# A change to a kernel

A Trainium2 kernel in Tile for eight cores. Each change is traced through the code before it is run; then its result is given, and at the end why.

## The inputs

From the reference program:

~~~python
D_MODEL = 1024
BATCH = 1
SEQ = 2048
DEPTH = 1
GRID_W = 64
CTX_LEN = 256
M_HEADS = 4
M_HEAD_DIM = D_MODEL // M_HEADS
M_WIDTH = M_HEADS * M_HEAD_DIM
P_GROUPS = 4
P_WIDTH = D_MODEL // 2
P_GROUP_DIM = P_WIDTH // P_GROUPS
POOL_WINDOWS = (2, 4, 8, 16)
CHUNK = 128
N_DIR = 2
N_GATE_COLS = N_DIR * 2 * M_HEADS
N_BRANCH = 2
IN_SIZES = (M_WIDTH, M_WIDTH, M_WIDTH, M_WIDTH, M_WIDTH, N_GATE_COLS, P_WIDTH, P_WIDTH, N_BRANCH * D_MODEL)
IN_WIDTH = sum(IN_SIZES)
EPS = 1e-6
M_INIT = -1e30
kernel_name = 'hybrid_mlstm_pool_flow_block'
_drawn_inputs = setup_float32
def setup_float32(seed: int = 0) -> dict:
    key = jax.random.key(0)
    ks = jax.random.split(key, 20)
    def nrm(k, shape, s):
        return jax.random.normal(k, shape, jnp.float32) * s
    i_b = nrm(ks[8], (DEPTH, N_DIR, 1, M_HEADS), 0.1)
    f_b = jnp.linspace(3.0, 6.0, M_HEADS, dtype=jnp.float32) + nrm(ks[9], (DEPTH, N_DIR, 1, M_HEADS), 0.1)
    return {
        'x': nrm(ks[0], (BATCH, SEQ, D_MODEL), 1.0),
        'c': nrm(ks[1], (BATCH, D_MODEL), 1.0),
        'ctx': nrm(ks[2], (BATCH, CTX_LEN, D_MODEL), 1.0),
        'c_ctx': nrm(ks[3], (D_MODEL,), 1.0),
        'norm_w': 1.0 + nrm(ks[4], (DEPTH, D_MODEL), 0.02),
        'ada_w': nrm(ks[5], (DEPTH, D_MODEL, 3 * D_MODEL), 0.5 * D_MODEL ** -0.5),
        'ada_b': nrm(ks[6], (DEPTH, 3 * D_MODEL), 0.01),
        'in_w': nrm(ks[7], (DEPTH, D_MODEL, IN_WIDTH), D_MODEL ** -0.5),
        'gate_b': jnp.concatenate([i_b, f_b], axis=2).reshape(DEPTH, N_GATE_COLS),
        'head_norm_w': 1.0 + nrm(ks[10], (DEPTH, M_WIDTH), 0.02),
        'pool_w': nrm(ks[11], (DEPTH, P_GROUPS, P_GROUP_DIM, P_GROUP_DIM), P_GROUP_DIM ** -0.5),
        'pool_scale': 1.0 + nrm(ks[12], (DEPTH, P_WIDTH), 0.1),
        'branch_m_w': nrm(ks[13], (DEPTH, M_WIDTH, D_MODEL), M_WIDTH ** -0.5),
        'branch_p_w': nrm(ks[14], (DEPTH, P_WIDTH, D_MODEL), P_WIDTH ** -0.5),
        'out_w': nrm(ks[15], (DEPTH, D_MODEL, D_MODEL), D_MODEL ** -0.5),
        'final_norm_w': 1.0 + nrm(ks[16], (D_MODEL,), 0.02),
    }
def setup_float32(seed=0):
    import zlib
    import numpy as np
    out = dict(_drawn_inputs(seed))
    spreads = {}
    factors = {'ctx': 22.337,
     'c_ctx': 39.923,
     'norm_w': 8.0,
     'ada_b': 8.0,
     'head_norm_w': 64.0,
     'pool_scale': 5.643,
     'final_norm_w': 8.224}
    for name, (base, spread) in spreads.items():
        noise = np.random.default_rng([zlib.crc32(name.encode()), seed]).standard_normal(out[name].shape)
        drawn = base * np.exp(spread * noise) if base else spread * noise
        out[name] = __import__('jax').numpy.asarray(drawn.astype(out[name].dtype))
    for name, factor in factors.items():
        out[name] = (out[name] * factor).astype(out[name].dtype)
    return out
def setup_inputs():
    return {k: jnp.asarray(v).astype(jnp.bfloat16) for k, v in setup_float32(0).items()}
~~~

## The kernel

This version passes the check below. Parts that the changes do not touch are left out, as marked.

~~~python
import numpy as np
import ml_dtypes
import concourse.bass as bass
import concourse.tile as tile
from concourse import mybir
from concourse.libnrt import PhysicalAddress, get_dma_mask_from_physical, logical_to_physical_core_id
from concourse.kernels.custom_comms.mesh import (
    tile_mesh_allgather_device,
    tile_mesh_alltoall_device,
)
F32 = mybir.dt.float32
BF = mybir.dt.bfloat16
HF = mybir.dt.float16
LOG512 = 9 * 0.6931471805599453
ACT = mybir.ActivationFunctionType
OP = mybir.AluOpType
CORES = ("core_a", "core_b", "hbm")
GROUPS = [list(range(8))]
POOL_W = (2, 4, 8, 16)
SHARED = dict(
    xr="xin", mg="xin", mT="xin", os="xs", xs="xs", m1="xs", junk="xin",
    ev="wa", to="wa", gz="wa", pm="xin", mx="wa", tz="wa", pw="wa", num="wa", hh="xs", y="xs", dg="wa", jk="junk",
)
BUFS = dict(xin=3, xs=3, wa=5, C=3, ss=6)
NEG = -1e30
EPS = 1e-6
def input_shard_spec():
    return {
        "ada_w": (None, None, CORES),
        "ada_b": (None, CORES),
    }
def _window(q, w, n):
    return max(q - w // 2, 0), min(q + w - w // 2, n)
def _pool_tables():
    col = np.zeros((8, 128, 2, 128), np.float32)
    cnt = np.zeros((8, 128, 16), np.float32)
    for r in range(8):
        s, w = r % 2, POOL_W[r // 2]
        def place(half, local):
            return local if half == 0 else 2047 - local
        for kind, half in ((0, s), (1, 1 - s)):
            for p in range(128):
                c = place(half, p) % 64
                r2 = p // 64 if kind == 0 else 1 - p // 64
                for c2 in range(64):
                    lo, hi = _window(place(s, c2) % 64, w, 64)
                    if lo <= c < hi:
                        col[r, p, kind, 64 * r2 + c2] = 1.0 / (hi - lo)
        for q in range(16):
            lo, hi = _window(place(s, 64 * q) // 64, w, 32)
            cnt[r, :, q] = 1.0 / (hi - lo)
    return col.reshape(8, 128, 256), cnt
def kernel(tc, ins, outs):
    nc = tc.nc
    V, S, G, T, SP = nc.vector, nc.scalar, nc.gpsimd, nc.tensor, nc.sync
    bf = ml_dtypes.bfloat16
    eye = np.eye(128, dtype=np.float32)
    rev = slice(None, None, -1)
    col_t, cnt_t = _pool_tables()
    table = np.zeros((8, 128, 656), np.float32)
    for r in range(8):
        half = [
            eye.astype(bf).view(np.uint16), eye[::-1].astype(bf).view(np.uint16), (-eye).astype(bf).view(np.uint16),
            eye.astype(np.float16).view(np.uint16), eye[::-1].astype(np.float16).view(np.uint16),
            (eye if r % 2 == 0 else eye[::-1]).astype(np.float16).view(np.uint16),
        ]
        packed = np.ascontiguousarray(np.concatenate(half, axis=1)).view(np.float32)
        table[r, :, 0:384] = packed
        table[r, :, 384:512] = eye
        table[r, :, 512:640] = np.ascontiguousarray(col_t[r].astype(bf)).view(np.float32)
        table[r, :, 640:656] = cnt_t[r]
    d_tab = nc.inline_tensor(np.ascontiguousarray(table.reshape(1024, 656).view(np.int32)), name="c_tab")
    x, ctx = ins["x"], ins["ctx"]
    in_w = ins["in_w"][0].rearrange("(k p) c -> p k c", p=128)
    vpid = V.partition_id()
    vs = V.snap(vpid % 2)
    vh = V.snap(vpid // 2)
    partner = V.snap(vh * 2 + (1 - vs))
    with (
        tc.sbuf_pool(name="per", bufs=1) as per,
        tc.sbuf_pool(name="wk", bufs=2) as wk,
        tc.tile_pool(name="dr", bufs=1, space=bass.MemoryType.DRAM) as dr,
# ... lines 83 to 88 left out
    ):
        def P(shape, dt, name, tag=None):
            return per.tile(shape, dt, name=name, tag=tag or name)
        def W_(shape, dt, name, bufs=2):
            tag = SHARED.get(name, name)
            return wk.tile(shape, dt, name=name, tag=tag, bufs=BUFS.get(tag, bufs))
        def MM(shape=(128, 512)):
            return pmm.tile(list(shape), F32, name="mm", tag="mm")
        def TR(dt=BF):
            return ptr.tile([128, 8, 128], dt, name="tr", tag="tr")
        def SM(shape, dt=F32):
            return psm.tile(list(shape), dt, name="sm", tag="sm")
        nhalf = P([128, 1], F32, "nhalf")
        V.memset(nhalf[:], -0.5)
        def rsqrt(t, eps):
            V.tensor_scalar(t[:], t[:], eps, None, OP.add)
            return G.tensor_tensor(t[:], t[:], nhalf[:], OP.pow)
        wrm = P([128, 512], BF, "wrm", tag="tz0")
        V.memset(wrm[:], 0.5)
        def keep_warm(n):
            m = MM()
            for i in range(n):
                T.matmul(m[:], wrm[:, 0:128], wrm[:], start=i == 0, stop=i == n - 1)
# ... lines 112 to 116 left out
        S.dma_start(out=vecs[0:8, :], in_=ins["c"][0, :].rearrange("(k p) -> k p", p=128))
        SP.dma_start(out=ada[:, 0:4, :], in_=ada_w[:, 0:4, :])
        S.dma_start(out=vecs[8:16, :], in_=ins["c_ctx"][:].rearrange("(k p) -> k p", p=128))
        warm = P([128, 1], F32, "warm")
        S.activation(warm[:], nhalf[:], ACT.Tanh)
        SP.dma_start(out=ada[:, 4:8, :], in_=ada_w[:, 4:8, :])
        pid = SP.partition_id()
        s_ = SP.snap(pid % 2)
        h_ = SP.snap(pid // 2)
        S.dma_start(out=vecs[16:19, :], in_=ins["ada_b"][0, :].rearrange("(k p) -> k p", p=128))
        S.dma_start(out=vecs[19:27, :], in_=ins["norm_w"][0, :].rearrange("(k p) -> k p", p=128))
        tab = P([128, 384], I32, "tab")
        SP.dma_start(out=tab[:, 0:64], in_=d_tab[bass.ds(pid * 128, 128), 0:64])
        cbv = tab[:, 0:192].bitcast(BF)
        ident, exch, negi = cbv[:, 0:128], cbv[:, 128:256], cbv[:, 256:384]
        chv = tab[:, 192:384].bitcast(HF)
        identh, exchh, perm = chv[:, 0:128], chv[:, 128:256], chv[:, 256:384]
        xT = P([128, 8, 1024], HF, "xT", tag="t16")
        cT = P([128, 8, 256], HF, "cT", tag="t4")
        fT = P([128, 8, 256], HF, "fT")
        xraw = P([128, 8, 1024], BF, "xraw", tag="cb16")
        wqp = P([128, 8, 528], BF, "wqp", tag="t8q")
        gbb = P([128, 16], BF, "gbb")
        wkv = P([128, 8, 512], BF, "wkv", tag="t8a")
        for i in range(8):
            SP.dma_start(out=xraw[:, i, :], in_=x[0, bass.ds(s_ * (1920 - 256 * i) + 128 * i, 128), :])
            if i == 3:
                SP.dma_start(out=tab[:, 64:384], in_=d_tab[bass.ds(pid * 128, 128), 64:384])
                SP.dma_start(out=gbb[:], in_=ins["gate_b"][0, :].partition_broadcast(128))
                SP.dma_start(out=wqp[:, :, 384:400], in_=in_w[:, :, 5120:5136])
                SP.dma_start(out=wqp[:, :, 256:384], in_=in_w[:, :, bass.ds(h_ * 128 + 5136, 128)])
                SP.dma_start(out=wkv[:, :, 0:256], in_=in_w[:, :, bass.ds(h_ * 256 + 1024, 256)])
                SP.dma_start(out=wkv[:, :, 256:512], in_=in_w[:, :, bass.ds(h_ * 256 + 2048, 256)])
        vec2 = P([3, 128], BF, "vec2")
        SP.dma_start(out=vec2[0:2, :], in_=ins["head_norm_w"][0, bass.ds(h_ * 256, 256)].rearrange("(k p) -> k p", p=128))
        SP.dma_start(out=vec2[2:3, :], in_=ins["pool_scale"][0:1, bass.ds(h_ * 128, 128)])
        th = P([16, 128], F32, "th")
        S.activation(th[:], vecs[0:16, :], ACT.Tanh, scale=0.5)
        V.scalar_tensor_tensor(vecs[0:16, :], th[:], 1.0, vecs[0:16, :], OP.add, OP.mult)
        vps = SM([128, 16], BF)
        T.transpose(vps[:], vecs[0:16, :], ident[0:16, 0:16])
        sT = P([128, 16], BF, "sT")
        V.tensor_copy(sT[:], vps[:])
        vps = SM([128, 27], BF)
        T.transpose(vps[:], vecs[0:27, :], ident[0:27, 0:27])
        vT = P([128, 30], F32, "vT")
        V.tensor_copy(vT[:, 0:27], vps[:])
# ... lines 164 to 169 left out
        for b in range(3):
            V.tensor_scalar(mod[:, 2 * b : 2 * b + 2], mps[:, 2 * b : 2 * b + 2], 0.5, vT[:, 16 + b : 17 + b], OP.mult, OP.add)
        craw = P([128, 2, 1024], BF, "craw", tag="t8n")
        mall = P([128, 8, 6], F32, "mall")
        tile_mesh_allgather_device(tc, mall[:], mod[:], "R p f -> S p R f", replica_groups=GROUPS)
        mv = mall[:].rearrange("p r f -> p (r f)").rearrange("p (b v) -> p b v", v=2)
        for j in range(2):
            SP.dma_start(out=craw[:, j, :], in_=ctx[0, bass.ds(s_ * (128 - 256 * j) + 128 * j, 128), :])
        tabf = P([128, 272], I32, "tabf")
        SP.dma_start(out=tabf[:], in_=d_tab[bass.ds(pid * 128, 128), 384:656])
        eyef = tabf[:, 0:128].bitcast(F32)
        colf = tabf[:, 128:256].bitcast(BF)
        rcnt = tabf[:, 256:272].bitcast(F32)
        SP.dma_start(out=wqp[:, :, 0:256], in_=in_w[:, :, bass.ds(h_ * 256, 256)])
        xfin = []
        for i in range(2):
            t = P([128, 1024], BF, f"xf{i}")
            SP.dma_start(out=t[:], in_=x[0, bass.ds(pid * 128 if i == 0 else 1920 - pid * 128, 128), :])
            xfin.append(t)
        SP.dma_start(out=wqp[:, :, 400:528], in_=in_w[:, :, bass.ds(h_ * 128 + 5648, 128)])
        woz = P([128, 8, 512], BF, "woz", tag="t8w")
        SP.dma_start(out=woz[:, :, 0:256], in_=in_w[:, :, bass.ds(h_ * 256 + 3072, 256)])
        SP.dma_start(out=woz[:, :, 256:512], in_=in_w[:, :, bass.ds(h_ * 256 + 4096, 256)])
        plw = P([128, 128], BF, "plw")
        SP.dma_start(out=plw[:], in_=ins["pool_w"][0].rearrange("g c d -> (g c) d")[bass.ds(h_ * 128, 128), :])
        last_pow = [None]
        def nt_pair(name):
            return P([128, 2], F32, name)
        def nt_square(src, ss, on_act):
            junk = W_([128, 1024], BF, "junk")
            if on_act:
                S.activation(junk[:], src, ACT.Square, accum_out=ss)
            else:
                V.scalar_tensor_tensor(junk[:], src, 1.0, src, OP.mult, OP.mult, accum_out=ss)
        def nt_root(ss):
            if last_pow[0] is None:
                G.tensor_scalar(ss[:], ss[:], 1024 * EPS, None, OP.add)
            else:
                with tc.issue_after(last_pow[0].ins):
                    G.tensor_scalar(ss[:], ss[:], 1024 * EPS, None, OP.add)
            last_pow[0] = G.tensor_tensor(ss[:], ss[:], nhalf[:].to_broadcast([128, 2]), OP.pow)
        def nt_mul(src, ss):
            xs = W_([128, 1024], HF, "xs")
            V.tensor_scalar(xs[:], src, ss, 32.0, OP.mult, OP.mult)
            return xs
        def nt_scale(src, ss, pm, mm=False, xs=None):
            xs = nt_mul(src, ss) if xs is None else xs
            tp = pmm.tile([128, 8, 128], HF, name="mm", tag="mm") if mm else TR(HF)
            for k in range(8):
                T.transpose(tp[:, k, :], xs[:, k * 128 : k * 128 + 128], pm)
            return tp
        def nt_out(tp, dst, i, on_act):
            (S.copy if on_act else V.tensor_copy)(dst[:, :, i * 128 : i * 128 + 128], tp[:])
        jobs = [(xraw[:, i, :], xT, i) for i in range(8)] + [(craw[:, j, :], cT, j) for j in range(2)]
        ssp = [nt_pair(f"ssp{n}") for n in range(6)]
        tps = {}
        aff = P([128, 2, 8], F32, "aff")
        def affine(dst, v, sl, split):
            for k in range(8):
                o = dst[:, k, sl]
                if split and k >= 6 and dst is xT:
                    G.tensor_scalar(o, o, aff[:, v, k : k + 1], mv[:, k, v : v + 1], OP.mult, OP.add)
                elif split and k >= 5:
                    S.activation(o, o, ACT.Identity, scale=aff[:, v, k : k + 1], bias=mv[:, k, v : v + 1])
                else:
                    V.tensor_scalar(o, o, aff[:, v, k : k + 1], mv[:, k, v : v + 1], OP.mult, OP.add)
        kv = P([128, 10, 514], HF, "kv", tag="kv")
        V.memset(kv[:, :, 512:513], 1.0 / 32)
        gall = P([128, 10, 16], F32, "gall")
        gsel = P([128, 4, 10], F32, "gsel")
        psb = P([128, 12, 128], BF, "psb")
        def lhs(t, k):
            return xT[:, k, t * 128 : t * 128 + 128] if t < 8 else cT[:, k, (t - 8) * 128 : (t - 8) * 128 + 128]
        def mm_gp(t):
            g = MM([128, 144])
            n0 = 0 if t < 8 else 128
            for k in range(8):
                T.matmul(g[:, n0:144], lhs(t, k), wqp[:, k, 256 + n0 : 400], start=k == 0, stop=k == 7)
            return g
        def ev_gp(t, g):
            V.tensor_tensor(gall[:, t, :], g[:, 128:144], gbb[:], OP.add)
            if t < 8:
                S.copy(psb[:, t, :], g[:, 0:128])
        def proj_gp(t):
            ev_gp(t, mm_gp(t))
        def mm_kv(t):
            m = MM()
            for k in range(8):
                T.matmul(m[:], lhs(t, k), wkv[:, k, :], start=k == 0, stop=k == 7)
            return m
        def ev_kv(t, m):
            S.copy(kv[:, t, 0:256], m[:, 0:256])
            V.tensor_scalar(kv[:, t, 256:512], m[:, 256:512], 1.0 / 32, None, OP.mult)
        def proj_kv(t):
            ev_kv(t, mm_kv(t))
        Pl = P([128, 5, 32, 64], HF, "Pl", tag="t20")
        G.memset(Pl[:, 0, 0:8, :], 0.0)
        def pool_cols(b):
            m = MM()
            for j in range(4):
                i = 4 * b + j
                kind = i // 8
                T.matmul(m[:, j * 128 : j * 128 + 128], psb[:, i if i < 8 else 19 - i, :], colf[:, kind * 128 : kind * 128 + 128], start=True, stop=True)
            S.copy(Pl[:, 0, 8 + 8 * b : 16 + 8 * b, :].rearrange("p a b -> p (a b)"), m[:])
        mix = {}
        def pool_mean():
            t = W_([128, 16, 64], HF, "xs")
            V.tensor_tensor(
                t[:], Pl[:, bass.ds(V.snap(vh + 1), 1), bass.ds(V.snap(vs + 8), 16), :].rearrange("p o a b -> p (o a) b"),
                rcnt.unsqueeze(2).to_broadcast([128, 16, 64]), OP.mult,
            )
            mix["mean"] = t
        def pool_mix():
            tp = TR()
            for i in range(8):
                T.transpose(tp[:, i, :], psb[:, i, :], ident)
            mx = W_([128, 1024], BF, "xs")
            V.tensor_tensor(mx[:], mix["mean"][:].rearrange("p a b -> p (a b)"), tp[:].rearrange("p a b -> p (a b)"), OP.subtract)
            mix["mx"] = mx
        qT = P([128, 2, 1024], HF, "qT")
        kT = P([128, 2, 1024], HF, "kT")
        def proj_q(j, n):
            m = MM()
            for k in range(8):
                T.matmul(m[:], wqp[:, k, j * 128 : j * 128 + 128], xT[:, k, n * 512 : n * 512 + 512], start=k == 0, stop=k == 7)
            S.mul(qT[:, j, n * 512 : n * 512 + 512], m[:], 1.0 / 256)
        def trans_k(n):
            tp = TR(HF)
            for c in range(4):
                for j in range(2):
                    T.transpose(tp[:, j * 4 + c, :], kv[:, 4 * n + c, j * 128 : j * 128 + 128], identh)
            V.tensor_copy(kT[:, :, n * 512 : n * 512 + 512], tp[:].rearrange("p (j c) t -> p j (c t)", j=2))
        Gt = P([128, 8, 256], BF, "Gt")
        late = []
        def flush():
            while late:
                late.pop(0)()
        def proj_oz(t):
            m = MM()
            for k in range(8):
                T.matmul(m[:], lhs(t, k), woz[:, k, :], start=k == 0, stop=k == 7)
            to = W_([128, 512], BF, "to")
            S.activation(to[:], m[:], ACT.Tanh, scale=0.5)
            def gate():
                gz = W_([128, 256], F32, "gz")
                V.scalar_tensor_tensor(gz[:], to[:, 0:256], 1.0, m[:, 256:512], OP.add, OP.mult)
                V.scalar_tensor_tensor(Gt[:, t, :], to[:, 256:512], 1.0, gz[:], OP.add, OP.mult)
            late.append(gate)
        tzs = [P([128, 512], BF, f"tz{b}") for b in range(2)]
        def proj_zp(blk):
            z = MM()
            for k in range(8):
                T.matmul(z[:], wqp[:, k, 400:528], xT[:, k, blk * 512 : blk * 512 + 512], start=k == 0, stop=k == 7)
            tz = W_([128, 512], BF, "to")
            S.activation(tz[:], z[:], ACT.Tanh, scale=0.5)
            late.append(lambda: V.scalar_tensor_tensor(tzs[blk][:], tz[:], 1.0, z[:], OP.add, OP.mult))
        tga = None
        def proj_g(*parts):
            m = MM()
            o = 0
            for hf, i, a, b in parts:
                dst = m[:, o : o + b - a]
                for k in range(8):
                    w = wgA[a // 512][:, k, a % 512 : a % 512 + b - a] if hf == 0 else wgBt[:, k, a:b]
                    T.matmul(dst, fT[:, k, i * 128 : i * 128 + 128], w, start=k == 0, stop=k == 7)
                late.append(lambda dst=dst, c=hf * 1024 + a, i=i: S.activation(tga[:, i, c : c + dst.shape[-1]], dst, ACT.Tanh, scale=0.5))
                o += b - a
        def sq(i, on_act=True):
            nt_square(jobs[i][0], ssp[i // 2][:, i % 2 : i % 2 + 1], on_act)
        def xs_mul(i):
            return nt_mul(jobs[i][0], ssp[i // 2][:, i % 2 : i % 2 + 1])
        def xs(i, scaled=None):
            pm = perm if i < 10 else identh if i == 10 else exchh
            tps[i] = nt_scale(jobs[i][0], ssp[i // 2][:, i % 2 : i % 2 + 1], pm, i in (1, 3, 5, 7), scaled)
        def xo(i, on_act):
            nt_out(tps.pop(i), jobs[i][1], jobs[i][2], on_act)
        jobs += [(xfin[i][:], fT, i) for i in range(2)]
        sq(0)
        sq(1, False)
        nt_root(ssp[0])
        sq(2)
        sq(3)
        nt_root(ssp[1])
        for i in range(4):
            xs(i)
        keep_warm(4)
        xo(0, True)
        xo(1, False)
        for v in range(2):
            V.scalar_tensor_tensor(aff[:, v, :], mv[:, 8:16, v], 1.0, vT[:, 19:27], OP.add, OP.mult)
        xo(2, True)
        tp = tps.pop(3)
        S.copy(xT[:, 5:8, 384:512], tp[:, 5:8, :])
        affine(xT, 0, slice(0, 256), True)
        V.tensor_copy(xT[:, 0:5, 384:512], tp[:, 0:5, :])
        g = [mm_gp(t) for t in range(2)]
        affine(xT, 0, slice(256, 512), True)
        g += [mm_gp(t) for t in range(2, 4)]
        sq(4)
        sq(5, False)
        nt_root(ssp[2])
        sq(6)
        sq(7)
# ... lines 373 to 400 left out
        for t in range(4, 8):
            ev_gp(t, g[t - 4])
        gps = SM([8, 128])
        T.transpose(gps[:], mv[:, 16:24, 0], eyef)
        m4 = mm_kv(4)
        xo(8, False)
        xo(9, True)
        grow = P([8, 128], BF, "grow", tag="th")
        V.tensor_scalar(grow[:], gps[:], 0.5, None, OP.mult)
        dG = dr.tile([8, 128], BF, name="dG")
        SP.dma_start(out=dG[:], in_=grow[:])
        affine(cT, 1, slice(0, 256), True)
        vps = SM([128, 3], BF)
        T.transpose(vps[:], vec2[:], ident[0:3, 0:3])
        m5 = mm_kv(5)
        ev_kv(4, m4)
        V.tensor_copy(vT[:, 27:30], vps[:])
        hn4 = P([128, 3], F32, "hn4")
        V.tensor_scalar(hn4[:, 0:2], vT[:, 27:29], 4.0, None, OP.mult)
        V.tensor_scalar(hn4[:, 2:3], vT[:, 29:30], 0.5, None, OP.mult)
        def own_p():
            V.tensor_copy(psb[:, 8:12, :].rearrange("p a b -> p (a b)"), pr[:, bass.ds(partner, 1), :])
        pr = P([128, 8, 512], BF, "pr", tag="t8p")
        tile_mesh_allgather_device(tc, pr[:], psb[:, 4:8, :].rearrange("p a b -> p (a b)"), "R p f -> S p R f", replica_groups=GROUPS)
        for t in (8, 9):
            proj_gp(t)
        m6 = mm_kv(6)
        for q, off in enumerate((vs * 8 + vh, vs * 8 + vh + 4, vh + 8 - vs * 8, vh + 12 - vs * 8)):
            V.tensor_copy(gsel[:, q, :], gall[:, :, bass.ds(V.snap(off), 1)])
        ev_kv(5, m5)
        ev_kv(6, m6)
        gr = SM([10, 4, 128])
        for q in range(4):
            T.transpose(gr[:, q, :], gsel[:, q, :], eyef)
        rows = P([10, 4, 128], F32, "rows")
        V.tensor_copy(rows[:], gr[:])
        fpre = rows[:, 1:4:2, :]
        lf = P([10, 2, 128], F32, "lf")
        V.scalar_tensor_tensor(lf[:], fpre, -1.0, fpre, OP.mult, OP.max)
        S.activation(lf[:], lf[:], ACT.Exp, scale=-1.0)
        S.activation(lf[:], lf[:], ACT.Ln, bias=1.0)
        wgA = [P([128, 8, 512], BF, f"wgA{n}", tag=f"t8w{n}") for n in range(2)]
        for n in range(2):
            SP.dma_start(out=wgA[n][:], in_=in_w[:, :, 6160 + 512 * n : 6672 + 512 * n])
        fnw = P([128, 1024], BF, "fnw")
        SP.dma_start(out=fnw[:], in_=ins["final_norm_w"][:].partition_broadcast(128))
        proj_kv(8)
        own_p()
        pool_cols(0)
        m9 = mm_kv(9)
        m7 = mm_kv(7)
        V.scalar_tensor_tensor(lf[:], fpre, 0.0, lf[:], OP.min, OP.subtract)
        zero = P([10, 128], F32, "zero", tag="th")
        V.memset(zero[:], 0.0)
        b_ = P([10, 2, 128], F32, "b_")
        a_ = P([10, 2, 128], F32, "a_")
        cm = P([10, 2, 128], F32, "cm")
        V.tensor_tensor_scan(b_[:, 0, :], lf[:, 0, :], zero[:], 0.0, OP.add, OP.add)
        V.tensor_tensor_scan(b_[:, 1, rev], lf[:, 1, rev], zero[:], 0.0, OP.add, OP.add)
        V.tensor_tensor(a_[:], rows[:, 0:4:2, :], b_[:], OP.subtract)
        V.tensor_tensor_scan(cm[:, 0, :], a_[:, 0, :], a_[:, 0, :], NEG, OP.max, OP.max)
        V.tensor_tensor_scan(cm[:, 1, rev], a_[:, 1, rev], a_[:, 1, rev], NEG, OP.max, OP.max)
        ev_kv(9, m9)
        ev_kv(7, m7)
        er = SM([1, 4, 10])
        for q, col in enumerate((cm[:, 0, 127:128], b_[:, 0, 127:128], cm[:, 1, 0:1], b_[:, 1, 0:1])):
            T.transpose(er[:, q, :], col, eyef[0:10, 0:10])
        ends = P([1, 4, 10], F32, "ends")
        V.tensor_copy(ends[:], er[:])
        mn = P([1, 2, 10], F32, "mn")
        mp = P([1, 2, 10], F32, "mp")
        V.memset(mn[:], 0.0)
        V.memset(mp[:], NEG)
        V.tensor_tensor_scan(mn[:, 0, 8:10], ends[:, 0, 8:10], ends[:, 1, 8:10], NEG, OP.max, OP.add)
        V.tensor_tensor_scan(mn[:, 0, 0:8], ends[:, 0, 0:8], ends[:, 1, 0:8], mn[:, 0, 9:10], OP.max, OP.add)
        msend = P([1, 8], F32, "msend")
        V.tensor_copy(msend[:], mn[:, 0, 0:8])
        mrecv = P([1, 8, 8], F32, "mrecv")
        tile_mesh_allgather_device(tc, mrecv[:], msend[:], "R p f -> S p R f", replica_groups=GROUPS)
        V.tensor_copy(mp[:, 0, 9:10], mn[:, 0, 8:9])
        V.tensor_copy(mp[:, 0, 0:1], mn[:, 0, 9:10])
        V.tensor_copy(mp[:, 0, 1:8], mn[:, 0, 0:7])
        ones1 = P([1, 128], F32, "ones1")
        V.memset(ones1[:], 1.0)
        dcr = P([1, 2, 10], F32, "dcr")
        dec = P([1, 2, 10], F32, "dec")
        mcol = P([10, 2, 2], F32, "mcol")
        decb = P([128, 2, 10], F32, "decb")
        tri = P([10, 2, 3, 128], F32, "tri")
        qc = P([128, 2, 3, 10], F32, "qc")
        negM = P([10, 2, 128], F32, "negM")
        wrow = P([10, 2, 128], HF, "wrow")
        nbc = P([128, 2, 1024], F32, "nbc", tag="t8n")
        wbc = P([128, 2, 1024], HF, "wbc", tag="t4")
        dM = dr.tile([2, 8, 128], F32, name="dM")
        dW = dr.tile([2, 8, 128], HF, name="dW")
        def gate_rows_1(d):
            V.tensor_tensor(dcr[:, d, :], ends[:, 2 * d + 1, :], mn[:, d, :], OP.subtract)
            V.tensor_tensor(dec[:, d, :], dcr[:, d, :], mp[:, d, :], OP.add)
            S.activation(dec[:, d, :], dec[:, d, :], ACT.Exp)
        def gate_rows_2(d):
            n = 10 - 2 * d
            cps = SM([128, 16])
            T.matmul(cps[0:10, 0:1], mp[:, d, :], eyef[0:1, 0:1], start=True, stop=True)
            T.matmul(cps[0:10, 1:2], dcr[:, d, :], eyef[0:1, 0:1], start=True, stop=True)
            T.matmul(cps[:, 2:12], ones1[:], dec[:, d, :], start=True, stop=True)
            V.tensor_copy(mcol[:, d, :], cps[0:10, 0:2])
            V.tensor_copy(decb[:, d, :], cps[:, 2:12])
            V.tensor_scalar(negM[0:n, d, :], cm[0:n, d, :], mcol[0:n, d, 0:1], -1.0, OP.max, OP.mult)
            S.activation(tri[0:n, d, 2, :], a_[0:n, d, :], ACT.Exp, bias=mcol[0:n, d, 1:2])
            SP.dma_start(out=dM[d], in_=negM[0:8, d, :])
            S.activation(wrow[0:n, d, :], negM[0:n, d, :], ACT.Exp, bias=mcol[0:n, d, 0:1])
            SP.dma_start(out=dW[d], in_=wrow[0:8, d, :])
            SP.dma_start(out=nbc[:, d, :], in_=dM[d].rearrange("a b -> (a b)").partition_broadcast(128))
            SP.dma_start(out=wbc[:, d, :], in_=dW[d].rearrange("a b -> (a b)").partition_broadcast(128))
            V.tensor_tensor(tri[0:n, d, 1, :], negM[0:n, d, :], b_[0:n, d, :], OP.subtract)
            V.tensor_scalar(tri[0:n, d, 1, :], tri[0:n, d, 1, :], LOG512, 80.0, OP.subtract, OP.min)
            S.activation(tri[0:n, d, 1, :], tri[0:n, d, 1, :], ACT.Exp)
            V.tensor_copy(tri[0:n, d, 0, :], a_[0:n, d, :])
        def gate_rows_3(d):
            n = 10 - 2 * d
            qps = SM([128, 3, 10])
            for q in (2, 0, 1):
                T.transpose(qps[:, q, 0:n], tri[0:n, d, q, :], eyef[0:n, 0:n])
            V.tensor_copy(qc[:, d, :, 0:n], qps[:, :, 0:n])
        Wt = P([128, 8, 2, 128], HF, "Wt")
        def intra_mask(d):
            sgn = 1 if d == 0 else -1
            G.affine_select(
                nbc[:, d, :].rearrange("p (c t) -> p c t", c=8), nbc[:, d, :].rearrange("p (c t) -> p c t", c=8),
                pattern=[[0, 8], [sgn, 128]], compare_op=OP.is_ge, fill=NEG, base=0, channel_multiplier=-sgn,
            )
        def intra_weights(d, cs):
            for c in cs:
                S.activation(Wt[:, c, d, :], nbc[:, d, c * 128 : c * 128 + 128], ACT.Exp, bias=qc[:, d, 0, c : c + 1])
        def outer_rhs(d, c):
            ev = W_([128, 257], HF, "ev")
            V.tensor_scalar(ev[:], kv[:, c, 256:513], qc[:, d, 2, c : c + 1], None, OP.mult)
            return ev
        def outer(d, c, ev):
            us = []
            for j in range(2):
                u = MM([128, 257])
                T.matmul(u[:], kv[:, c, j * 128 : j * 128 + 128], ev[:], start=True, stop=True)
                us.append(u)
            return us
        def advance(d, c, old, us):
            new = W_([128, 2, 257], F32, "C")
            for j in range(2):
                if old is None:
                    V.tensor_copy(new[:, j, :], us[j][:])
                else:
                    V.scalar_tensor_tensor(new[:, j, :], old[:, j, :], decb[:, d, c : c + 1], us[j][:], OP.mult, OP.add)
            return new
        gate_rows_1(0)
        proj_q(0, 0)
        pool_cols(1)
        sq(10)
        sq(11)
        nt_root(ssp[5])
        gate_rows_2(0)
        pool_cols(2)
        intra_mask(0)
        proj_q(1, 0)
        proj_q(0, 1)
        gate_rows_3(0)
        levels = [(1, 1, 1, 31), (2, 2, 2, 29), (3, 4, 4, 25), (4, 8, 8, 17)]
        with tc.issue_after(last_pow[0].ins):
            for lv, step, base, n in levels:
                a = base // 2 if lv > 1 else 0
                last_sum = G.tensor_tensor(Pl[:, lv, base : base + n, :], Pl[:, lv - 1, a : a + n, :], Pl[:, lv - 1, a + step : a + step + n, :], OP.add)
        Cball = P([128, 2, 8, 2, 257], HF, "Cball", tag="cb16")
        def b_rows():
            V.tensor_copy(mp[:, 1, 7:8], mrecv[:, bass.ds(partner, 1), 7])
            V.tensor_tensor_scan(mn[:, 1, 7::-1], ends[:, 2, 7::-1], ends[:, 3, 7::-1], mp[:, 1, 7:8], OP.max, OP.add)
            V.tensor_copy(mp[:, 1, 0:7], mn[:, 1, 1:8])
            gate_rows_1(1)
        qTw = P([128, 2, 2, 1024], HF, "qTw", tag="t8w")
        def q_weighted(d):
            V.tensor_tensor(qTw[:, d, :, :], qT[:], wbc[:, d, :].unsqueeze(1).to_broadcast([128, 2, 1024]), OP.mult)
        def final_affine():
            with tc.issue_after(last_sum.ins):
                for k in range(8):
                    G.tensor_scalar(fT[:, k, :], fT[:, k, :], aff[:, 0, k : k + 1], mv[:, k, 0:1], OP.mult, OP.add)
        order = [8, 9] + list(range(8))
        after = {
            0: [lambda: proj_zp(0)],
            1: [lambda: xs(10, sc[0]), lambda: xs(11, sc[1]), lambda: proj_zp(1)],
            2: [lambda: xo(10, False), lambda: xo(11, True), final_affine, lambda: proj_oz(0)],
            3: [b_rows, lambda: proj_oz(1), lambda: trans_k(0)],
            4: [lambda: proj_oz(2), lambda: gate_rows_2(1)],
            5: [lambda: intra_mask(1), lambda: proj_oz(3), lambda: trans_k(1)],
            6: [lambda: proj_oz(4), lambda: gate_rows_3(1), pool_mean],
            7: [lambda: proj_oz(5), pool_mix],
            8: [lambda: proj_oz(6)],
            9: [],
        }
        st = None
        evs = [outer_rhs(0, 8), outer_rhs(0, 9)]
        sc = [xs_mul(10), xs_mul(11)]
        proj_q(1, 1)
        for n, c in enumerate(order):
            us = outer(0, c, evs.pop(0))
            st = advance(0, c, st, us)
            if n < 8:
                evs.append(outer_rhs(0, order[n + 2]))
            flush()
            if n >= 1 and n < 9:
                S.copy(Cball[:, 0, order[n + 1], :, :], st[:])
            if n >= 3:
                intra_weights(0, [n - 3])
# ... lines 612 to 614 left out
        def load_ow(n):
            SP.dma_start(out=ow[:, 4 * n : 4 * n + 4, :], in_=ins["out_w"][0].rearrange("(k p) c -> p k c", p=128)[:, 4 * n : 4 * n + 4, :])
        Cw = P([128, 2, 257], HF, "Cw")
        V.tensor_copy(Cw[:], st[:])
        Cr = P([128, 8, 514], HF, "Cr", tag="t8a")
        tile_mesh_allgather_device(tc, Cr[:], Cw[:].rearrange("p a b -> p (a b)"), "R p f -> S p R f", replica_groups=GROUPS)
        load_ow(0)
        gbc = P([128, 1024], BF, "gbc", tag="psb")
        SP.dma_start(out=gbc[:], in_=dG[:].rearrange("a b -> (a b)").partition_broadcast(128))
# ... lines 624 to 626 left out
        def pool_out(blk):
            y = MM()
            T.matmul(y[:], plw[:], mix["mx"][:, 512 * blk : 512 * blk + 512], start=True, stop=True)
            V.scalar_tensor_tensor(
                sendp[:, 4 * blk : 4 * blk + 4, :].rearrange("p a b -> p (a b)"), y[:], hn4[:, 2:3], tzs[blk][:], OP.mult, OP.mult
            )
# ... lines 633 to 643 left out
        def load_gB(n):
            SP.dma_start(out=wgBt[:, :, 512 * n : 512 * n + 512], in_=in_w[:, :, 7184 + 512 * n : 7696 + 512 * n])
# ... lines 646 to 648 left out
        def scores(c):
            tk = slice(c * 128, c * 128 + 128)
            sp = SM([128, 128])
            for j in range(2):
                T.matmul(sp[:], kT[:, j, tk], qT[:, j, tk], start=j == 0, stop=j == 1)
            return sp
        def weigh(c, sp):
            pw = W_([128, 2, 128], HF, "pw")
            V.tensor_tensor(pw[:], Wt[:, c, :, :], sp[:].unsqueeze(1).to_broadcast([128, 2, 128]), OP.mult)
            return pw
        def numer(c, pw):
            tk = slice(c * 128, c * 128 + 128)
            num = []
            for d in range(2):
                m = MM([128, 257])
                for j in range(2):
                    T.matmul(m[:], qTw[:, d, j, tk], Cball[:, d, c, j, :], start=j == 0, stop=False)
                T.matmul(m[:], pw[:, d, :], kv[:, c, 256:513], start=False, stop=True)
                num.append(m)
            return num
        def absolute(num):
            den = W_([128, 2], F32, "den")
            for d in range(2):
                S.activation(den[:, d : d + 1], num[d][:, 256:257], ACT.Abs)
            return den
        def denom(c, num, den):
            V.tensor_tensor(den[:], den[:], qc[:, :, 1, c], OP.max)
            V.reciprocal(den[:], den[:])
            hh = W_([128, 257], F32, "hh")
            G.memset(hh[:, 256:257], (256 * EPS) ** 0.5)
            S.activation(hh[:, 0:256], num[0][:, 0:256], ACT.Copy, scale=den[:, 0:1])
            return hh
        def combine(num, den, hh):
            V.scalar_tensor_tensor(hh[:, 0:256], num[1][:, 0:256], den[:, 1:2], hh[:, 0:256], OP.mult, OP.add)
            jk = W_([128, 257], BF, "jk")
            sq = W_([128, 1], F32, "sq")
            S.activation(jk[:], hh[:], ACT.Square, accum_out=sq[:])
            return sq
        def gate_y(c, hh, sq):
            y = W_([128, 256], BF, "y")
            V.scalar_tensor_tensor(y[:], hh[:, 0:256], sq[:], Gt[:, c, :], OP.mult, OP.mult)
            return y
        def trans_y(y):
            tp = TR()
            for j in range(2):
                T.transpose(tp[:, j, :], y[:, j * 128 : j * 128 + 128], ident)
            return tp
        def out_y(c, tp):
            for j in range(2):
                S.mul(send[:, c, j * 128 : j * 128 + 128], tp[:, j, :], hn4[:, j : j + 1])
# ... lines 699 to 701 left out
        def load_late():
            load_ow(1)
            t = P([128, 4, 1024], BF, "bp", tag="t8a")
            SP.dma_start(out=t[:], in_=ins["branch_p_w"][0].rearrange("(k p) c -> p k c", p=128))
            bpw.append(t)
        def scale_ow_pool(k, n):
            o = ow[:, k, n * 512 : n * 512 + 512]
            G.tensor_tensor(o, o, gbc[:, n * 512 : n * 512 + 512], OP.mult)
        def scale_ow(k):
            V.tensor_tensor(ow[:, k, :], ow[:, k, :], gbc[:], OP.mult)
        def load_bm():
            for n in range(2):
                t = P([128, 4, 1024], BF, f"bm{n}", tag=f"t8w{n}")
                SP.dma_start(out=t[:], in_=ins["branch_m_w"][0].rearrange("(k p) c -> p k c", p=128)[:, 4 * n : 4 * n + 4, :])
                bmw.append(t)
        def f_bp(i, n):
            cs = slice(n * 512, n * 512 + 512)
            yp = MM()
            for h in range(4):
                T.matmul(yp[:], recvp[:, 2 * h + i, :], bpw[0][:, h, cs], start=h == 0, stop=h == 3)
            late.append(
                lambda: V.scalar_tensor_tensor(mgs[i][:, cs], tga[:, i, 1024 + n * 512 : 1536 + n * 512], 1.0, yp[:], OP.add, OP.mult)
            )
# ... lines 725 to 791 left out
        S.activation(warm[:], warm[:], ACT.Sqrt, scale=0.0)
        def branch_m(i, n, mid=None):
            cs = slice(n * 512, n * 512 + 512)
            ym = MM()
            for h in range(4):
                if h == 3 and mid:
                    mid()
                for j in range(2):
                    T.matmul(ym[:], recv[:, 2 * h + i, j * 128 : j * 128 + 128], bmw[h // 2][:, 2 * (h % 2) + j, cs], start=h + j == 0, stop=h + j == 4)
            m1 = W_([128, 512], BF, "m1")
            V.scalar_tensor_tensor(m1[:], tga[:, i, n * 512 : n * 512 + 512], 1.0, ym[:], OP.add, OP.mult)
            V.tensor_tensor(mgs[i][:, cs], mgs[i][:, cs], m1[:], OP.add)
        oall = [P([128, 2, 8, 512], BF, "oall0", tag="cb16"), P([128, 2, 8, 512], BF, "oall1", tag="t16")]
        def merged_T(i, n, mT):
            tp = TR()
            for k in range(4):
                c = 512 * n + 128 * k
                T.transpose(tp[:, k, :], mgs[i][:, c : c + 128], ident if i == 0 else exch)
            S.copy(mT[:, 4 * n : 4 * n + 4, :], tp[:, 0:4, :])
        def chip_mask(chip, src, dst):
            a, b = (PhysicalAddress.from_phys(logical_to_physical_core_id(chip[0] + r, chip[1], trn_type="TRN2")) for r in (src, dst))
            return a, b, get_dma_mask_from_physical(a.phys, b.phys)
        def slot(i, r):
            return r if i == 0 else 7 - r
# ... lines 816 to 835 left out
        def store_own(i, n):
            out, cs = outs[0][0], slice(n * 512, n * 512 + 512)
            with tc.If(pid == 0):
                SP.dma_start(out=out[0:128, cs] if i == 0 else out[1920:2048, cs], in_=own[i, n][:])
        def store(i, n):
            out, cs = outs[0][0], slice(n * 512, n * 512 + 512)
            with tc.If(pid == 0):
                rows_ = out[128:1024, cs] if i == 0 else out[1024:1920, cs]
                SP.dma_start(out=rows_.rearrange("(r p) c -> p r c", p=128), in_=oall[i][:, n, 1 - i : 8 - i])
        def project(i, m, q, mT, half):
            a, b = pieces[i][q]
            for k in range(4 * half, 4 * half + 4):
                T.matmul(m[q], mT[:, k, :], ow[:, k, a:b], start=False, stop=k == 7)
        def square(i, m, q):
            junk = W_([128, 512], BF, "jk")
            S.activation(junk[:, 0 : m[q].shape[-1]], m[q], ACT.Square, accum_out=s2[i][:, q : q + 1])
        def partial(i):
            if len(pieces[i]) == 2:
                V.tensor_scalar(s2[i][:, 0:1], s2[i][:, 0:1], 1024 * EPS, None, OP.add)
            else:
                V.tensor_scalar(s2[i][:, 0:1], s2[i][:, 0:1], s2[i][:, 1:2], 1024 * EPS, OP.add, OP.add)
        def finish(i, ss, weighted, m):
            q = len(pieces[i])
            S.activation(ss[:, q - 1 : q], ss[:, q - 1 : q], ACT.Sqrt, bias=ss[:, 0:1])
            own[f"root{i}"] = V.reciprocal(ss[:, 0:1], ss[:, q - 1 : q])
            os_ = [P([128, 512], BF, f"os{i}{n}", tag=("tz0", "tz1", "lf", "negM")[2 * i + n]) for n in range(2)]
            if q == 3:
                V.scalar_tensor_tensor(os_[1][:, 256:512], m[2], ss[:, 0:1], fnw[:, 768:1024], OP.mult, OP.mult)
                S.mul(os_[1][:, 0:256], weighted[1][:, 0:256], ss[:, 0:1])
                V.tensor_scalar(os_[0][:, 0:256], weighted[0][:, 0:256], ss[:, 0:1], None, OP.mult)
                S.mul(os_[0][:, 256:512], weighted[0][:, 256:512], ss[:, 0:1])
            else:
                V.tensor_scalar(os_[0][:], weighted[0][:], ss[:, 0:1], None, OP.mult)
                S.mul(os_[1][:], weighted[1][:], ss[:, 0:1])
            for n in range(2):
                own[i, n] = os_[n]
            with tc.issue_after(root.ins if i == 0 else own["root0"].ins):
                deliver(i)
        own = {}
        pieces = [[(0, 512), (512, 1024)], [(0, 512), (512, 768), (768, 1024)]]
        s2 = [W_([128, 3], F32, "ss2") for i in range(2)]
        for i in range(2):
            mT = W_([128, 8, 128], BF, "mT")
            branch_m(i, 0)
            branch_m(i, 1, lambda: merged_T(i, 0, mT))
            m = []
            for a, b in pieces[i]:
                m.append(MM([128, b - a])[:])
                T.matmul(m[-1], ident, xfin[i][:, a:b], start=True, stop=False)
            project(i, m, 0, mT, 0)
            merged_T(i, 1, mT)
            for q in range(1, len(m)):
                project(i, m, q, mT, 0)
            weighted = [W_([128, 512], F32, "pm") for n in range(2)]
            for q, (a, b) in enumerate(pieces[i]):
                project(i, m, q, mT, 1)
                square(i, m, q)
                if q == len(m) - 2:
# ... lines 894 to 903 left out
~~~

## The check

Each version is built for the chip and then run in the instruction-level simulator with its race detector on. The run must end, and the outputs must be finite and agree with the reference within bounds. A version can fail by a data race, a semaphore race, a deadlock, NaN or inf, wrong values, a read of memory that it has not written, or a refusal by the build. The simulator fills memory that was never written with NaN and refuses most reads of bytes that still belong to an earlier tile. Tile gives a tile its slot at its first write; tiles of one tag take their slots in the order in which the code first writes them, while other ready work may be reordered; a deadlock over slots is found when the kernel is built.

## Change 1, to the kernel above

~~~diff
--- before.py
+++ after.py
@@ -61,7 +61,8 @@
     for r in range(8):
         half = [
             eye.astype(bf).view(np.uint16), eye[::-1].astype(bf).view(np.uint16), (-eye).astype(bf).view(np.uint16),
-            eye.astype(np.float16).view(np.uint16), eye[::-1].astype(np.float16).view(np.uint16),
+            eye.astype(np.float16).view(np.uint16),
+            (eye[::-1] if r % 2 == 0 else eye).astype(np.float16).view(np.uint16),
             (eye if r % 2 == 0 else eye[::-1]).astype(np.float16).view(np.uint16),
         ]
         packed = np.ascontiguousarray(np.concatenate(half, axis=1)).view(np.float32)
@@ -130,7 +131,7 @@
         cbv = tab[:, 0:192].bitcast(BF)
         ident, exch, negi = cbv[:, 0:128], cbv[:, 128:256], cbv[:, 256:384]
         chv = tab[:, 192:384].bitcast(HF)
-        identh, exchh, perm = chv[:, 0:128], chv[:, 128:256], chv[:, 256:384]
+        identh, perm2, perm = chv[:, 0:128], chv[:, 128:256], chv[:, 256:384]
         xT = P([128, 8, 1024], HF, "xT", tag="t16")
         cT = P([128, 8, 256], HF, "cT", tag="t4")
         fT = P([128, 8, 256], HF, "fT")
@@ -181,11 +182,9 @@
         colf = tabf[:, 128:256].bitcast(BF)
         rcnt = tabf[:, 256:272].bitcast(F32)
         SP.dma_start(out=wqp[:, :, 0:256], in_=in_w[:, :, bass.ds(h_ * 256, 256)])
-        xfin = []
+        xfin = P([128, 2, 1024], BF, "xfin")
         for i in range(2):
-            t = P([128, 1024], BF, f"xf{i}")
-            SP.dma_start(out=t[:], in_=x[0, bass.ds(pid * 128 if i == 0 else 1920 - pid * 128, 128), :])
-            xfin.append(t)
+            SP.dma_start(out=xfin[:, i, :], in_=x[0, bass.ds(pid * 128 if i == 0 else 1920 - pid * 128, 128), :])
         SP.dma_start(out=wqp[:, :, 400:528], in_=in_w[:, :, bass.ds(h_ * 128 + 5648, 128)])
         woz = P([128, 8, 512], BF, "woz", tag="t8w")
         SP.dma_start(out=woz[:, :, 0:256], in_=in_w[:, :, bass.ds(h_ * 256 + 3072, 256)])
@@ -202,12 +201,13 @@
             else:
                 V.scalar_tensor_tensor(junk[:], src, 1.0, src, OP.mult, OP.mult, accum_out=ss)
         def nt_root(ss):
+            n = ss.shape[-1]
             if last_pow[0] is None:
                 G.tensor_scalar(ss[:], ss[:], 1024 * EPS, None, OP.add)
             else:
                 with tc.issue_after(last_pow[0].ins):
                     G.tensor_scalar(ss[:], ss[:], 1024 * EPS, None, OP.add)
-            last_pow[0] = G.tensor_tensor(ss[:], ss[:], nhalf[:].to_broadcast([128, 2]), OP.pow)
+            last_pow[0] = G.tensor_tensor(ss[:], ss[:], nhalf[:].to_broadcast([128, n]), OP.pow)
         def nt_mul(src, ss):
             xs = W_([128, 1024], HF, "xs")
             V.tensor_scalar(xs[:], src, ss, 32.0, OP.mult, OP.mult)
@@ -221,7 +221,7 @@
         def nt_out(tp, dst, i, on_act):
             (S.copy if on_act else V.tensor_copy)(dst[:, :, i * 128 : i * 128 + 128], tp[:])
         jobs = [(xraw[:, i, :], xT, i) for i in range(8)] + [(craw[:, j, :], cT, j) for j in range(2)]
-        ssp = [nt_pair(f"ssp{n}") for n in range(6)]
+        ssp = [nt_pair(f"ssp{n}") for n in range(5)] + [P([128, 1], F32, "ssp5")]
         tps = {}
         aff = P([128, 2, 8], F32, "aff")
         def affine(dst, v, sl, split):
@@ -336,14 +336,15 @@
                 o += b - a
         def sq(i, on_act=True):
             nt_square(jobs[i][0], ssp[i // 2][:, i % 2 : i % 2 + 1], on_act)
-        def xs_mul(i):
-            return nt_mul(jobs[i][0], ssp[i // 2][:, i % 2 : i % 2 + 1])
         def xs(i, scaled=None):
-            pm = perm if i < 10 else identh if i == 10 else exchh
-            tps[i] = nt_scale(jobs[i][0], ssp[i // 2][:, i % 2 : i % 2 + 1], pm, i in (1, 3, 5, 7), scaled)
+            tps[i] = nt_scale(jobs[i][0], ssp[i // 2][:, i % 2 : i % 2 + 1], perm, i in (1, 3, 5, 7), scaled)
         def xo(i, on_act):
             nt_out(tps.pop(i), jobs[i][1], jobs[i][2], on_act)
-        jobs += [(xfin[i][:], fT, i) for i in range(2)]
+        apid = S.partition_id()
+        aother = S.snap(1 - apid % 2)
+        vother = V.snap(1 - vs)
+        gpid = G.partition_id()
+        gother = G.snap((1 - gpid % 2) * 128)
         sq(0)
         sq(1, False)
         nt_root(ssp[0])
@@ -424,11 +425,14 @@
         tile_mesh_allgather_device(tc, pr[:], psb[:, 4:8, :].rearrange("p a b -> p (a b)"), "R p f -> S p R f", replica_groups=GROUPS)
         for t in (8, 9):
             proj_gp(t)
-        m6 = mm_kv(6)
+        m8 = mm_kv(8)
+        own_p()
         for q, off in enumerate((vs * 8 + vh, vs * 8 + vh + 4, vh + 8 - vs * 8, vh + 12 - vs * 8)):
             V.tensor_copy(gsel[:, q, :], gall[:, :, bass.ds(V.snap(off), 1)])
         ev_kv(5, m5)
-        ev_kv(6, m6)
+        ev_kv(8, m8)
+        kvr = P([128, 8, 514], HF, "kvr", tag="t8p")
+        tile_mesh_allgather_device(tc, kvr[:], kv[:, 8, :], "R p f -> S p R f", replica_groups=GROUPS, stream="ctx")
         gr = SM([10, 4, 128])
         for q in range(4):
             T.transpose(gr[:, q, :], gsel[:, q, :], eyef)
@@ -444,10 +448,8 @@
             SP.dma_start(out=wgA[n][:], in_=in_w[:, :, 6160 + 512 * n : 6672 + 512 * n])
         fnw = P([128, 1024], BF, "fnw")
         SP.dma_start(out=fnw[:], in_=ins["final_norm_w"][:].partition_broadcast(128))
-        proj_kv(8)
-        own_p()
+        m6 = mm_kv(6)
         pool_cols(0)
-        m9 = mm_kv(9)
         m7 = mm_kv(7)
         V.scalar_tensor_tensor(lf[:], fpre, 0.0, lf[:], OP.min, OP.subtract)
         zero = P([10, 128], F32, "zero", tag="th")
@@ -460,7 +462,7 @@
         V.tensor_tensor(a_[:], rows[:, 0:4:2, :], b_[:], OP.subtract)
         V.tensor_tensor_scan(cm[:, 0, :], a_[:, 0, :], a_[:, 0, :], NEG, OP.max, OP.max)
         V.tensor_tensor_scan(cm[:, 1, rev], a_[:, 1, rev], a_[:, 1, rev], NEG, OP.max, OP.max)
-        ev_kv(9, m9)
+        ev_kv(6, m6)
         ev_kv(7, m7)
         er = SM([1, 4, 10])
         for q, col in enumerate((cm[:, 0, 127:128], b_[:, 0, 127:128], cm[:, 1, 0:1], b_[:, 1, 0:1])):
@@ -488,6 +490,7 @@
         decb = P([128, 2, 10], F32, "decb")
         tri = P([10, 2, 3, 128], F32, "tri")
         qc = P([128, 2, 3, 10], F32, "qc")
+        turned = P([10, 128], F32, "turned")
         negM = P([10, 2, 128], F32, "negM")
         wrow = P([10, 2, 128], HF, "wrow")
         nbc = P([128, 2, 1024], F32, "nbc", tag="t8n")
@@ -508,6 +511,8 @@
             V.tensor_copy(decb[:, d, :], cps[:, 2:12])
             V.tensor_scalar(negM[0:n, d, :], cm[0:n, d, :], mcol[0:n, d, 0:1], -1.0, OP.max, OP.mult)
             S.activation(tri[0:n, d, 2, :], a_[0:n, d, :], ACT.Exp, bias=mcol[0:n, d, 1:2])
+            if d == 0:
+                S.activation(turned[:], a_[:, 0, rev], ACT.Exp, bias=mcol[:, 0, 1:2])
             SP.dma_start(out=dM[d], in_=negM[0:8, d, :])
             S.activation(wrow[0:n, d, :], negM[0:n, d, :], ACT.Exp, bias=mcol[0:n, d, 0:1])
             SP.dma_start(out=dW[d], in_=wrow[0:8, d, :])
@@ -519,10 +524,14 @@
             V.tensor_copy(tri[0:n, d, 0, :], a_[0:n, d, :])
         def gate_rows_3(d):
             n = 10 - 2 * d
-            qps = SM([128, 3, 10])
+            qps = SM([128, 4, 10])
             for q in (2, 0, 1):
                 T.transpose(qps[:, q, 0:n], tri[0:n, d, q, :], eyef[0:n, 0:n])
-            V.tensor_copy(qc[:, d, :, 0:n], qps[:, :, 0:n])
+            if d == 0:
+                T.transpose(qps[:, 3, :], turned[:], eyef[0:10, 0:10])
+            V.tensor_copy(qc[:, d, :, 0:n], qps[:, 0:3, 0:n])
+            if d == 0:
+                V.tensor_copy(qc[:, 0, 2, 9:10], qps[:, 3, 9:10])
         Wt = P([128, 8, 2, 128], HF, "Wt")
         def intra_mask(d):
             sgn = 1 if d == 0 else -1
@@ -555,8 +564,7 @@
         gate_rows_1(0)
         proj_q(0, 0)
         pool_cols(1)
-        sq(10)
-        sq(11)
+        nt_square(xfin[:, bass.ds(aother, 1), :].rearrange("p o c -> p (o c)"), ssp[5][:, 0:1], True)
         nt_root(ssp[5])
         gate_rows_2(0)
         pool_cols(2)
@@ -578,15 +586,23 @@
         qTw = P([128, 2, 2, 1024], HF, "qTw", tag="t8w")
         def q_weighted(d):
             V.tensor_tensor(qTw[:, d, :, :], qT[:], wbc[:, d, :].unsqueeze(1).to_broadcast([128, 2, 1024]), OP.mult)
-        def final_affine():
+        other = {}
+        def final_scale():
+            other["xs"] = nt_mul(xfin[:, bass.ds(vother, 1), :].rearrange("p o c -> p (o c)"), ssp[5][:, 0:1])
+        def final_transpose():
+            other["tp"] = nt_scale(None, None, perm2, xs=other["xs"])
+        def final_tiles():
+            t = W_([128, 8, 128], HF, "xs")
+            S.copy(t[:], other["tp"][:])
+            V.tensor_copy(fT[:, :, bass.ds(V.snap(vs * 128), 128)], xT[:, :, bass.ds(V.snap(vpid * 128), 128)])
             with tc.issue_after(last_sum.ins):
                 for k in range(8):
-                    G.tensor_scalar(fT[:, k, :], fT[:, k, :], aff[:, 0, k : k + 1], mv[:, k, 0:1], OP.mult, OP.add)
+                    G.tensor_scalar(fT[:, k, bass.ds(gother, 128)], t[:, k, :], aff[:, 0, k : k + 1], mv[:, k, 0:1], OP.mult, OP.add)
         order = [8, 9] + list(range(8))
         after = {
             0: [lambda: proj_zp(0)],
-            1: [lambda: xs(10, sc[0]), lambda: xs(11, sc[1]), lambda: proj_zp(1)],
-            2: [lambda: xo(10, False), lambda: xo(11, True), final_affine, lambda: proj_oz(0)],
+            1: [final_transpose, lambda: proj_zp(1)],
+            2: [final_tiles, lambda: proj_oz(0)],
             3: [b_rows, lambda: proj_oz(1), lambda: trans_k(0)],
             4: [lambda: proj_oz(2), lambda: gate_rows_2(1)],
             5: [lambda: intra_mask(1), lambda: proj_oz(3), lambda: trans_k(1)],
@@ -596,8 +612,10 @@
             9: [],
         }
         st = None
-        evs = [outer_rhs(0, 8), outer_rhs(0, 9)]
-        sc = [xs_mul(10), xs_mul(11)]
+        evs = [outer_rhs(0, 8)]
+        V.tensor_copy(kv[:, 9, :], kvr[:, bass.ds(partner, 1), :].rearrange("p o c -> p (o c)"))
+        evs.append(outer_rhs(0, 9))
+        final_scale()
         proj_q(1, 1)
         for n, c in enumerate(order):
             us = outer(0, c, evs.pop(0))
@@ -881,7 +899,7 @@
             m = []
             for a, b in pieces[i]:
                 m.append(MM([128, b - a])[:])
-                T.matmul(m[-1], ident, xfin[i][:, a:b], start=True, stop=False)
+                T.matmul(m[-1], ident, xfin[:, i, a:b], start=True, stop=False)
             project(i, m, 0, mT, 0)
             merged_T(i, 1, mT)
             for q in range(1, len(m)):
~~~

### Trace

1. Hunks in order.
- The second fp16 permutation becomes per-core `perm2`.
- `xfin` becomes one tile [128, 2, 1024].
- `nt_root` takes its width from `ss`, and `ssp5` becomes [128, 1].
- `xs_mul` and jobs 10 and 11 go. `aother`, `vother` and `gother` arrive on S, V and G.
- `mm_kv(8)` and `own_p()` move up. `kvr` (tag "t8p") receives a gather of `kv[:, 8, :]`.
- `m6` moves down, and tile 9's K/V projection disappears.
- `turned` is added, `qps` grows to four planes, and `qc[:, 0, 2, 9:10]` is rewritten.
- One square of the other `xfin` half replaces two. `final_scale`, `final_transpose` and `final_tiles` fill `fT`.
- `kv[:, 9, :]` is copied from `kvr`. The residual matmul reads `xfin[:, i, a:b]`.

2. Does `perm2` turn the right tile? Originally `fT` tile 0 is rows pid*128 forward, and tile 1 is rows 1920-pid*128 reversed through `exchh`. For pid 2 (s=0) the other half is index 1 and `perm2` is `eye[::-1]`, so it is reversed into column `gother` = 128. For pid 5 (s=1) the other half is index 0, `perm2` is `eye`, and `gother` = 0. Both match. `exchh` had one printed user, the removed choice in `xs`.

3. Does the copied own tile equal the old one? The load is `x[0, bass.ds(s_ * (1920 - 256 * i) + 128 * i, 128), :]`. For pid 2, tile i=2 starts at 256 = pid*128, forward, and lands at column 0. For pid 5, i=5 starts at 1920-1280+640 = 1280 = 1920-640, reversed by `perm`, and lands at column 128. For pid 7, i=7 starts at 1920-1792+896 = 1024 = 1920-896. `xT` already carries the affine on columns 0:512 in printed lines; the affine on columns 512:1024 is in left-out lines 373 to 400, and `proj_q(0, 1)` needs it equally. The other half gets its affine on G from `t`, so nothing is scaled twice.

4. Are the moved operands legal and ordered? `S.copy(t[:], other["tp"][:])` takes PSUM on ACT into SBUF, and G then reads only SBUF. `nt_scale(None, None, perm2, xs=other["xs"])` does not evaluate `nt_mul`. The square reads `xfin` at `aother`, a value snapped on S, in an S instruction; the V and G slices likewise use their own engines' values. `nt_root(ssp[5])` has n=1, and `ssp[5][:, 0:1]` is exactly that column.

5. Can the "xs" tag (3 slots) block? First writes run: the scaled half, `t`, `mean`, `mx`. The scaled half is last read by the transposes at trip 1, `t` by G after trip 2, and `mean` by `pool_mix` at trip 7. The fourth write, `mx`, needs the scaled half's slot, whose readers do not depend on `mx`. No cycle follows.

6. Does `kvr` overwrite `pr`? Both carry "t8p" in the one-buffer pool. `own_p()`, the printed reader of `pr`, now stands before the gather into `kvr`. The tag grows from 8*512*2 = 8192 to 8*514*2 = 8224 bytes, and `turned` adds 512 bytes; the total cannot be formed from printed lines. `kvr` is read before the recurrence.

7. PSUM order: around the move `m5` and `m8` are held where `m5` and `m6` were. Later `m6`, the `pool_cols(0)` bank and `m7` follow, evacuated by `ev_kv(6, m6)` and `ev_kv(7, m7)`. That is one "mm" tile fewer than proj 8, pool, `m9`, `m7`. `m8` reads `cT` tile 0, which the affine completes before `proj_gp(8)`.

8. Is the partner's tile the right context? For s=0, slot 8 is ctx 0:128 forward and slot 9 is ctx 128:256 forward. The partner has s=1, and its slot 8 starts at 128-256*0 = 128, reversed by its `perm`. `partner` = vh*2 + (1-vs) keeps h, so the weight columns agree. The received rows therefore run in reverse order relative to the local gate rows.

9. Do weights follow that reversal? `S.activation(turned[:], a_[:, 0, rev], ACT.Exp, bias=mcol[:, 0, 1:2])` reverses time, the transpose of [10, 128] into `qps[:, 3, :]` gives [128, 10], and column 9 replaces `qc[:, 0, 2, 9]`. `outer_rhs(0, 9)` multiplies the reversed rows by the reversed weights, and `outer` sums over rows. The sum is unchanged. The four planes take 160 bytes, within a 2 KiB bank, and nothing accumulates across the transposes. `gate_rows_3(0)` precedes `outer_rhs(0, 9)`.

10. Who writes every byte that the new gather reads? The source is `kv[:, 8, :]`, columns 0 to 513 of `kv = P([128, 10, 514], HF, "kv", tag="kv")`. `ev_kv(8, m8)` writes 0:256 and 256:512. `V.memset(kv[:, :, 512:513], 1.0 / 32)` writes 512 alone. Column 513 has no printed writer before the gather. Every earlier printed use stops at 512: `kv[:, c, 256:513]` in `outer_rhs` and `numer`, and slices below 256 elsewhere. So the passing code never met this pad, and the gather is a new read of one fp16 element in each of 128 partitions.

11. Could an earlier tile have filled it? Tag "kv" is printed for this tile alone, so its slot has no printed earlier owner. Either the bytes are the simulator's NaN fill or they belong to something else; neither is data. Left-out lines 373 to 400 might touch `kv`, but the printed helpers writing it never reach 513.

12. Is the pad consumed afterwards? `V.tensor_copy(kv[:, 9, :], kvr[:, bass.ds(partner, 1), :].rearrange("p o c -> p (o c)"))` reads `kvr` column 513 and stores it in `kv[:, 9, 513]`. No product reads column 513, so final output values would stay finite. The fault is the read itself, and the check names reading unwritten memory as a failure. By contrast the later state gather sends `Cw` [128, 2, 257], wholly written by its `V.tensor_copy(Cw[:], st[:])`.

13. Remaining places: `xfin[:, i, a:b]` has the same shape as before. The stream argument "ctx" belongs to an unseen helper, and nothing rests on it. Removing `ev_kv(9, m9)` leaves `kv` tile 9 supplied by the copy alone, which comes before `outer_rhs(0, 9)`.

14. Weighing: the permutations, time reversal, tag order and PSUM order all hold. One fault stands, and on every schedule: the gather of `kv[:, 8, :]` takes column 513, which no printed line writes. The forecast is a refused read of never-written memory at that gather, met before the copy would carry NaN onward. The doubt is whether an unconsumed pad is flagged as such or as NaN, or slips through.

Verdict before the run: it reads memory that it has not written, or goes out of bounds (chance of passing: 22 in 100).

### Result

The version read memory that it had not written, or went out of bounds.

~~~text
concourse.bass_interp.WorkerFailure: Worker process crashed during simulation: 4 (exit code 1)
Worker 4 raised RuntimeError: Attempt to read data for sbuf tensor kv_250 (id: 37) accessed memory that's partially uninitialized
~~~

## Trying a fix

Steps 10 and 14 found it: worker 4's message names `kv_250`, the source `kv[:, 8, :]` of the new gather, as partially uninitialized. Column 513 needs a writer. Widening the memset gives one before the gather and keeps the 514-wide payload; the other printed gathers send wholly written sources.

~~~diff
--- before.py
+++ after.py
@@ -235,5 +235,5 @@
                     V.tensor_scalar(o, o, aff[:, v, k : k + 1], mv[:, k, v : v + 1], OP.mult, OP.add)
         kv = P([128, 10, 514], HF, "kv", tag="kv")
-        V.memset(kv[:, :, 512:513], 1.0 / 32)
+        V.memset(kv[:, :, 512:514], 1.0 / 32)
         gall = P([128, 10, 16], F32, "gall")
         gsel = P([128, 4, 10], F32, "gsel")
~~~

The widened memset and `ev_kv(8, m8)` together write all 514 columns of `kv[:, 8, :]` before the gather. No product reads column 513, so values stay as intended, and no tile grows. The remaining risk is a fault that the refused read hid: the shared slot of `pr` and `kvr`, the partner's reversed rows, or the dynamic slices filling `fT`. Steps 2 to 9 hold on those, so a pass is likely. Chance of passing: 86 in 100.

The patched version passed the check.

The pass confirms that column 513 was the only fault this check reports; the patched version was not run on a chip. The patch cures the unwritten read by giving the bytes a writer, though no printed product uses them and the results stay as they were. It gives up neither an overlap nor a part of the change. Sending, receiving and copying only columns 0:513 is another place to mend, not run.

## Why change 1 failed

The deciding rule is the check's own: the source of a gather like this one may not hold memory that was never written, whether or not a result depends on the bytes. Before the change `outer_rhs` and `numer` stopped at `kv[:, c, 256:513]`, so the pad was never read in printed lines.

On a chip the pad would only be carried along as stale bits (not run): the copy is fp16 to fp16, and no printed line consumes that element.

The trace in hindsight. The forecast was right, by the right cause. Step 10 decided it, and step 12 holds in finding the pad unconsumed. The recounts of 8192 and 8224 bytes, the 160 bytes of `qps`, and the row starts 256, 1280 and 1024 agree with the code.

Steps 3 and 11 leaned partly on the left-out lines, and step 13 left the stream argument to an unseen helper. The result settles the doubt of step 14: an unconsumed pad is refused as an uninitialized read. The patched version passes with the permutations, the reversal and the tag order unchanged, so those hold under this check.

To carry over. When a change sends or copies a whole padded row where earlier reads took only part of it, add up the element ranges that were written and compare them with the row's full width.
